# Strassen weight blocks re-laid out: block sums partly formed by an accumulating DMA, signs of the seven-product scheme changed, SBUF pools re-divided

A Trainium2 kernel in Tile, reviewed for correctness before it was run.

## The reference

~~~python
import math
import jax, jax.numpy as jnp
from jax import lax
import numpy as np
D_MODEL = 2048
BATCH = 1
SEQ = 512
DEPTH = 1
CONV_WIDTH = D_MODEL // 2
CONV_KERNEL = 31
POOL_WIDTH = D_MODEL // 2
POOL_WINDOWS = (2, 4, 8, 16)
N_POOL_GROUPS = len(POOL_WINDOWS)
POOL_GROUP = POOL_WIDTH // N_POOL_GROUPS
POOL_OUT_GROUP = D_MODEL // N_POOL_GROUPS
MAX_WINDOW = max(POOL_WINDOWS)
N_BRANCHES = 2
IN_COLS = 2 * CONV_WIDTH + POOL_WIDTH + N_BRANCHES * D_MODEL
FFN_HIDDEN = int(math.ceil(8 * D_MODEL / 3 / 256)) * 256
DEEPNORM_ALPHA = (2.0 * DEPTH) ** 0.25
DEEPNORM_BETA = (8.0 * DEPTH) ** -0.25
LN_EPS = 1e-5
kernel_name = "hybrid_conv_pool_gated_deepnorm"
def layer_norm(x, g, b):
    xf = x.astype(jnp.float32)
    mu = jnp.mean(xf, axis=-1, keepdims=True)
    xc = xf - mu
    var = jnp.mean(xc * xc, axis=-1, keepdims=True)
    y = xc * lax.rsqrt(var + LN_EPS) * g.astype(jnp.float32) + b.astype(jnp.float32)
    return y.astype(x.dtype)
def conformer_conv_branch(u_glu, dw_kernel, dw_bias, ln_g, ln_b, w_conv_out):
    a, gate = jnp.split(u_glu, 2, axis=-1)
    u = a * jax.nn.sigmoid(gate)
    u = lax.conv_general_dilated(
        u, dw_kernel[:, None, :].astype(u.dtype),
        window_strides=(1,), padding=[(CONV_KERNEL - 1, 0)],
        dimension_numbers=("NWC", "WIO", "NWC"),
        feature_group_count=CONV_WIDTH) + dw_bias
    u = layer_norm(u, ln_g, ln_b)
    u = jax.nn.silu(u)
    return jnp.einsum("bsc,cd->bsd", u, w_conv_out)
def multiscale_pool_branch(u, w_pool, pool_scale):
    B, S, _ = u.shape
    ug = u.reshape(B, S, N_POOL_GROUPS, POOL_GROUP).astype(jnp.float32)
    cs = jnp.cumsum(ug, axis=1)
    cs_pad = jnp.concatenate(
        [jnp.zeros((B, MAX_WINDOW, N_POOL_GROUPS, POOL_GROUP), jnp.float32), cs], axis=1)
    pos = jnp.arange(S, dtype=jnp.float32)[None, :, None]
    pooled = []
    for i, w in enumerate(POOL_WINDOWS):
        lagged = lax.dynamic_slice_in_dim(cs_pad[:, :, i], MAX_WINDOW - w, S, axis=1)
        count = jnp.minimum(pos + 1.0, float(w))
        mean = (cs[:, :, i] - lagged) / count
        pooled.append(mean - ug[:, :, i])
    pooled = jnp.stack(pooled, axis=2).astype(u.dtype)
    y = jnp.einsum("bsgc,gcd->bsgd", pooled, w_pool)
    return y.reshape(B, S, D_MODEL) * pool_scale
def setup_inputs(seed: int = 0) -> dict:
    key = jax.random.key(seed)
    ks = jax.random.split(key, 17)
    L, D = DEPTH, D_MODEL
    f32 = jnp.float32
    nrm = lambda k, shape, s: jax.random.normal(k, shape, f32) * s
    return {
        "x": jax.random.normal(ks[0], (BATCH, SEQ, D), f32),
        "w_in": nrm(ks[1], (L, D, IN_COLS), D ** -0.5),
        "dw_kernel": nrm(ks[2], (L, CONV_KERNEL, CONV_WIDTH), CONV_KERNEL ** -0.5),
        "dw_bias": nrm(ks[3], (L, CONV_WIDTH), 0.02),
        "conv_ln_g": 1.0 + nrm(ks[4], (L, CONV_WIDTH), 0.02),
        "conv_ln_b": nrm(ks[5], (L, CONV_WIDTH), 0.02),
        "w_conv_out": nrm(ks[6], (L, CONV_WIDTH, D), CONV_WIDTH ** -0.5),
        "w_pool": nrm(ks[7], (L, N_POOL_GROUPS, POOL_GROUP, POOL_OUT_GROUP), POOL_GROUP ** -0.5),
        "pool_scale": 1.0 + nrm(ks[8], (L, D), 0.02),
        "w_out": nrm(ks[9], (L, D, D), D ** -0.5 * DEEPNORM_BETA),
        "ln1_g": 1.0 + nrm(ks[10], (L, D), 0.02),
        "ln1_b": nrm(ks[11], (L, D), 0.02),
        "w_ffn_in": nrm(ks[12], (L, D, 2 * FFN_HIDDEN), D ** -0.5),
        "w_ffn_out": nrm(ks[13], (L, FFN_HIDDEN, D), FFN_HIDDEN ** -0.5 * DEEPNORM_BETA),
        "ln2_g": 1.0 + nrm(ks[14], (L, D), 0.02),
        "ln2_b": nrm(ks[15], (L, D), 0.02),
    }
def reference(x, w_in, dw_kernel, dw_bias, conv_ln_g, conv_ln_b, w_conv_out,
              w_pool, pool_scale, w_out, ln1_g, ln1_b, w_ffn_in, w_ffn_out,
              ln2_g, ln2_b):
    h = x
    c0 = 2 * CONV_WIDTH
    c1 = c0 + POOL_WIDTH
    for l in range(DEPTH):
        proj = jnp.einsum("bsd,de->bse", h, w_in[l])
        u_conv = proj[..., :c0]
        u_pool = proj[..., c0:c1]
        gates = jax.nn.sigmoid(proj[..., c1:])
        g_conv, g_pool = jnp.split(gates, N_BRANCHES, axis=-1)
        y_conv = conformer_conv_branch(u_conv, dw_kernel[l], dw_bias[l],
                                       conv_ln_g[l], conv_ln_b[l], w_conv_out[l])
        y_pool = multiscale_pool_branch(u_pool, w_pool[l], pool_scale[l])
        merged = g_conv * y_conv + g_pool * y_pool
        mix = jnp.einsum("bsd,de->bse", merged, w_out[l])
        h = layer_norm(DEEPNORM_ALPHA * h + mix, ln1_g[l], ln1_b[l])
        gu = jnp.einsum("bsd,df->bsf", h, w_ffn_in[l])
        g, up = jnp.split(gu, 2, axis=-1)
        f = jnp.einsum("bsf,fd->bsd", jax.nn.silu(g) * up, w_ffn_out[l])
        h = layer_norm(DEEPNORM_ALPHA * h + f, ln2_g[l], ln2_b[l])
    return h
_first_inputs = setup_inputs
def setup_inputs(seed=0):
    import zlib
    import numpy as np
    out = dict(_first_inputs(seed))
    spreads = {}
    factors = {'dw_bias': 8.0,
     'conv_ln_g': 8.0,
     'conv_ln_b': 8.0,
     'pool_scale': 8.0,
     'ln1_g': 2.75,
     'ln1_b': 2.788,
     'ln2_g': 2.782,
     'ln2_b': 2.75}
    for name, (base, spread) in spreads.items():
        noise = np.random.default_rng([zlib.crc32(name.encode()), seed]).standard_normal(out[name].shape)
        drawn = base * np.exp(spread * noise) if base else spread * noise
        out[name] = __import__('jax').numpy.asarray(drawn.astype(out[name].dtype))
    for name, factor in factors.items():
        out[name] = (out[name] * factor).astype(out[name].dtype)
    return out
_narrow_inputs = setup_inputs
def setup_inputs(seed=0):
    out = dict(_narrow_inputs(seed))
    wider = {'conv_ln_g': 4.59, 'conv_ln_b': 4.26, 'pool_scale': 3.69, 'ln2_g': 3.12, 'ln2_b': 3.13}
    for name, times in wider.items():
        mean = out[name].mean()
        out[name] = (mean + times * (out[name] - mean)).astype(out[name].dtype)
    return out
_drawn_inputs = setup_inputs
def setup_inputs(seed=0):
    import zlib
    import numpy as np
    out = dict(_drawn_inputs(seed))
    spreads = {}
    factors = {}
    for name, (base, spread) in spreads.items():
        noise = np.random.default_rng([zlib.crc32(name.encode()), seed]).standard_normal(out[name].shape)
        drawn = base * np.exp(spread * noise) if base else spread * noise
        out[name] = __import__('jax').numpy.asarray(drawn.astype(out[name].dtype))
    for name, factor in factors.items():
        out[name] = (out[name] * factor).astype(out[name].dtype)
    return out
~~~

## The kernel before

This version passed the check below.

~~~python
from contextlib import ExitStack
import numpy as np
import concourse.bass as bass
import concourse.tile as tile
from concourse import mybir
from concourse._compat import with_exitstack
from concourse.masks import make_identity
F32 = mybir.dt.float32
F32R = mybir.dt.float32r
I32 = mybir.dt.int32
AF = mybir.ActivationFunctionType
ALU = mybir.AluOpType
PSUM = bass.MemoryType.PSUM
DRAM = bass.MemoryType.DRAM
P = 128
D = 2048
S = 512
H = S // 2
CW = 1024
TAPS = 31
HID = 5632
WINDOWS = (2, 4, 8, 16)
ALPHA = 2.0 ** 0.25
EPS = 1e-5
KT = D // P
TB = S // P
NCH = D // 512
NSUB = HID // 256
FO_RUNS = (5, 5, 5, 5, 2)
EARLY = 3
PLAIN = 3
TAPS_AHEAD = 6
C_DW = 0
C_DWB = C_DW + 8 * TAPS
C_CG = C_DWB + 8
C_CB = C_CG + 8
C_PS = C_CB + 8
C_G1 = C_PS + 16
C_B1 = C_G1 + 16
C_RC = C_B1 + 16
C_END = C_RC + 4 * 16
@with_exitstack
def block_kernel(ctx, tc, xT, x, w1, wgs, wpool, wconv, wout, wfs, wfo, prm, rows, out):
    nc = tc.nc
    const = ctx.enter_context(tc.tile_pool(name="const", bufs=1))
    dp = ctx.enter_context(tc.tile_pool(name="pairs", bufs=46))
    up = ctx.enter_context(tc.tile_pool(name="units", bufs=10))
    small = ctx.enter_context(tc.tile_pool(name="small", bufs=3))
    dram = ctx.enter_context(tc.tile_pool(name="dram", bufs=1, space=DRAM))
    pp = ctx.enter_context(tc.tile_pool(name="ps", bufs=8, space=PSUM))
    def pair(dt=F32, shape=(2, 512)):
        return dp.tile([P, *shape], dt, tag="d", name="d")
    def unit(dt=F32, shape=(512,)):
        return up.tile([P, *shape], dt, tag="u", name="u")
    def bank():
        return pp.tile([P, 512], F32, tag="ps", name="ps")
    ident = const.tile([P, P], F32, name="ident")
    make_identity(nc, ident)
    pr = const.tile([P, C_END], F32, name="pr")
    def col(c):
        return pr[:, c:c + 1]
    def f32(t):
        return t.bitcast(F32)
    def split_into(hi, lo, src, engine=None):
        nc.scalar.copy(hi, src)
        (engine or nc.vector).tensor_tensor(lo, src, f32(hi), op=ALU.subtract)
    def split(src, engine=None):
        shape = src.shape[1:]
        hi, lo = pair(F32R, shape), pair(F32R, shape)
        split_into(hi, lo, src, engine)
        return hi, lo
    def halves(ts):
        return [t[:, i, :] for t in ts for i in range(2)]
    blocks = []
    def stretch(ap, *lead):
        at = len(blocks)
        blocks.extend(ap[lead + (g,)] for g in range(ap.shape[len(lead)]))
        return at
    use = {}
    for g in range(4):
        use["glu", g] = stretch(w1, g)
    for g in range(PLAIN):
        use["gate", g] = stretch(w1, 4 + g)
    strassen = []
    strassen_order = [8, 9] + list(range(PLAIN, 8))
    for i, g in enumerate(strassen_order):
        use["gate", g] = stretch(wgs, i)
    strassen.append(range(use["gate", strassen_order[0]], len(blocks)))
    for g in range(4):
        use["yc", g] = stretch(wconv, g)
        use["yp", g] = stretch(wpool, g)
    for c in range(2):
        use["out", c] = stretch(wout, c)
    for i in range(2):
        for c in (2, 3):
            use["out", c, i] = stretch(wout, c)
    for s in range(EARLY):
        use["fe", s] = len(blocks)
        blocks.extend(wfs[s, g, 0] for g in range(4))
    for s in range(NSUB):
        use["fs", s] = stretch(wfs, s)
    strassen.append(range(use["fs", 0], len(blocks)))
    g0 = 0
    for r, n in enumerate(FO_RUNS):
        for c in range(NCH):
            use["fo", r, c] = len(blocks)
            blocks.extend(wfo[c, g] for g in range(g0, g0 + n))
        g0 += n
    def in_strassen(n):
        return any(n in r for r in strassen)
    raw, ready = {}, {}
    AHEAD_DMA, AHEAD = 3, 2
    def load(n):
        if n < len(blocks) and n not in raw:
            src = blocks[n]
            if in_strassen(n):
                ts = [pair(shape=(2, 2, 256)) for _ in range(2)]
                for i in range(2):
                    nc.sync.dma_start(ts[i], src[i])
                raw[n] = ts
                return
            t = pair(shape=src.shape[1:])
            for k in (0, 1) if n == 0 else (slice(0, 2),):
                nc.sync.dma_start(t[:, k], src[:, k])
            raw[n] = t
    def prepare(n):
        if n >= len(blocks) or n in ready:
            return
        load(n)
        t = raw[n]
        raw[n] = None
        if in_strassen(n):
            ready[n] = combine(t, 0 <= n - use["fs", 0] < 4 * EARLY)
            return
        hi, lo = pair(F32R, t.shape[1:]), pair(F32R, t.shape[1:])
        for k in range(2) if n == 0 else (slice(0, 2),):
            split_into(hi[:, k], lo[:, k], t[:, k])
        ready[n] = hi, lo
    def combine(t, early):
        b1, b2 = t
        b11, b21, b12, b22 = b1[:, 0], b1[:, 1], b2[:, 0], b2[:, 1]
        t1, t4, t3, t2 = b11, b21, b12, unit(shape=(2, 256))
        sub = lambda o, p, q: nc.vector.tensor_tensor(o, p, q, op=ALU.subtract)
        if not early:
            h1, l1 = split(b1)
        sub(t1, b12, b11)
        sub(t3, b22, b12)
        sub(t2, b22, t1)
        sub(t4, b21, t2)
        h2, l2 = unit(F32R, (2, 256)), unit(F32R, (2, 256))
        split_into(h2, l2, t2)
        h3, l3 = split(b2)
        h4, l4 = split(b1)
        ops = {6: (h2, l2), 7: (h3[:, 0], l3[:, 0]), 3: (h3[:, 1], l3[:, 1]),
               5: (h4[:, 0], l4[:, 0]), 4: (h4[:, 1], l4[:, 1])}
        if not early:
            ops.update({1: (h1[:, 0], l1[:, 0]), 2: (h1[:, 1], l1[:, 1])})
        return ops
    background = []
    per_step = [TAPS_AHEAD]
    def weights(n):
        s = in_strassen(n)
        ahead = 1 if s or in_strassen(n + 1) else 4 if n >= use["fo", len(FO_RUNS) - 2, NCH - 1] else AHEAD
        for i in range(ahead + 1):
            prepare(n + i)
        for i in range(ahead + 1, ahead + 1 + (1 if s else AHEAD_DMA)):
            load(n + i)
            if in_strassen(n + i):
                break
        for _ in range(min(per_step[0], len(background))):
            background.pop(0)()
        return ready.pop(n)
    def flush():
        while background:
            background.pop(0)()
    def spread(items, n):
        return [items[i * len(items) // n:(i + 1) * len(items) // n] for i in range(n)]
    def channel_major(at, n_blocks, hi, lo, ps=None, half=None, during=()):
        ps = ps or [bank() for _ in range(4)]
        sl = slice(0, 512) if half is None else slice(H * half, H * half + H)
        during = spread(during, n_blocks)
        for g in range(n_blocks):
            for f in during[g]:
                f()
            wh, wl = weights(at + g)
            for k in range(2):
                kt = 2 * g + k
                for c in range(4):
                    cs = slice(c * P, (c + 1) * P)
                    first = g == 0 and k == 0
                    last = g == n_blocks - 1 and k == 1
                    o = ps[c][:, sl]
                    nc.tensor.matmul(o, lhsT=wh[:, k, cs], rhs=hi[kt], start=first, stop=False)
                    nc.tensor.matmul(o, lhsT=wh[:, k, cs], rhs=lo[kt], start=False, stop=False)
                    nc.tensor.matmul(o, lhsT=wl[:, k, cs], rhs=hi[kt], start=False, stop=last)
        return ps
    def position_major(at, n_blocks, hi, lo, tbs, during=()):
        ps = {t: bank() for t in tbs}
        during = spread(during, n_blocks)
        for g in range(n_blocks):
            for f in during[g]:
                f()
            wh, wl = weights(at + g)
            for k in range(2):
                kt = 2 * g + k
                for t in tbs:
                    ts = slice(t * P, (t + 1) * P)
                    first = g == 0 and k == 0
                    last = g == n_blocks - 1 and k == 1
                    nc.tensor.matmul(ps[t], lhsT=hi[kt][:, ts], rhs=wh[:, k, :], start=first, stop=False)
                    nc.tensor.matmul(ps[t], lhsT=hi[kt][:, ts], rhs=wl[:, k, :], start=False, stop=False)
                    nc.tensor.matmul(ps[t], lhsT=lo[kt][:, ts], rhs=wh[:, k, :], start=False, stop=last)
        return ps
    def mean_rstd(stats):
        mv = small.tile([P, 2], F32, name="mv")
        nc.vector.bn_aggr(mv, stats)
        v = small.tile([P, 1], F32, name="v")
        nc.vector.tensor_scalar(v, mv[:, 1:2], EPS, None, op0=ALU.add)
        i = small.tile([P, 1], I32, name="i")
        nc.vector.tensor_scalar(i, v.bitcast(I32), 1, None, op0=ALU.logical_shift_right)
        vs = small.tile([P, 3], F32, name="vs")
        for k, f in enumerate((64.0, 16.0, 4.0)):
            nc.vector.tensor_scalar(vs[:, k:k + 1], v, f, None, op0=ALU.mult)
        y = small.tile([P, 1], F32, name="y")
        nc.vector.tensor_scalar(y.bitcast(I32), i, -1.0, float(0x5F3759DF - (3 << 23) - (1 << 31)),
                                op0=ALU.mult, op1=ALU.add)
        for k in range(3):
            t = small.tile([P, 1], F32, name="t")
            nc.vector.scalar_tensor_tensor(t, y, vs[:, k:k + 1], y, op0=ALU.mult, op1=ALU.mult)
            y2 = small.tile([P, 1], F32, name="y")
            nc.vector.scalar_tensor_tensor(y2, t, -3.0, y, op0=ALU.add, op1=ALU.mult)
            y = y2
        return mv[:, 0:1], y
    xh, xl, x_raw = [], [], []
    def load_x(g):
        t = pair()
        for k in (0, 1) if g == 0 else (slice(0, 2),):
            nc.scalar.dma_start(t[:, k], xT[:, 2 * g:2 * g + 2][:, k])
        x_raw.append(t)
    def split_x(g):
        if g == 5:
            nc.scalar.dma_start(pr, prm)
        while len(x_raw) < min(KT // 2, g + 3):
            load_x(len(x_raw))
        h, l = pair(F32R), pair(F32R)
        for k in (0, 1) if g == 0 else (slice(0, 2),):
            if g == 0:
                nc.vector.tensor_copy(h[:, k], x_raw[g][:, k])
            else:
                nc.scalar.copy(h[:, k], x_raw[g][:, k])
            nc.vector.tensor_tensor(l[:, k], x_raw[g][:, k], f32(h[:, k]), op=ALU.subtract)
        xh.extend(halves([h]))
        xl.extend(halves([l]))
    def conv_taps(u, c):
        u, acc = u
        def first():
            nc.scalar.activation(acc, u, AF.Identity, scale=col(C_DW + c * TAPS + TAPS - 1), bias=col(C_DWB + c))
        def tap(s):
            nc.vector.scalar_tensor_tensor(acc[:, s:], u[:, :S - s], col(C_DW + c * TAPS + TAPS - 1 - s),
                                           acc[:, s:], op0=ALU.mult, op1=ALU.add)
        background.append(first)
        for s in range(1, TAPS):
            background.append(lambda s=s: tap(s))
    warm = small.tile([P, 1], F32, name="warm")
    nc.gpsimd.memset(warm, 0.0)
    nc.scalar.activation(warm, warm, AF.Sigmoid)
    load_x(0)
    load(0)
    load(1)
    conv = []
    for g in range(4):
        ps = channel_major(use["glu", g], 8, xh, xl, during=[lambda i=i: split_x(i) for i in range(8)] if g == 0 else ())
        u, acc = pair(), pair()
        for i in range(2):
            sg = unit()
            nc.scalar.activation(sg, ps[2 + i], AF.Sigmoid)
            nc.vector.tensor_tensor(u[:, i], ps[i], sg, op=ALU.mult)
            conv_taps((u[:, i], acc[:, i]), 2 * g + i)
        conv.extend(halves([acc]))
    gates = [[dram.tile([P, 2, 512], F32, name=f"gate{g}_{i}") for i in range(2)] for g in range(10)]
    acts = [dram.tile([P, 2, 512], F32, name=f"conv{i}") for i in range(4)]
    def take(t):
        r = pair()
        nc.sync.dma_start(r, t)
        return r
    pooled = {}
    def pool_pair(i):
        w = WINDOWS[i]
        state = []
        def start():
            u = take(gates[8 + i // 2][i % 2])
            state[:] = u, 1, u
        def double():
            s, q, u = state
            n = pair()
            nc.vector.tensor_tensor(n[:, :, q:], s[:, :, q:], s[:, :, :S - q], op=ALU.add)
            nc.vector.tensor_copy(n[:, :, :q], s[:, :, :q])
            state[:] = n, 2 * q, u
        def finish():
            s, _, u = state
            for k in range(2):
                nc.vector.tensor_tensor(s[:, k, :w - 1], s[:, k, :w - 1],
                                        pr[:, C_RC + 16 * i:C_RC + 16 * i + w - 1], op=ALU.mult)
            nc.vector.scalar_tensor_tensor(s, s, 1.0 / w, u, op0=ALU.mult, op1=ALU.subtract)
            pooled[i] = [halves([t]) for t in split(s)]
        return [start] + [double] * (w.bit_length() - 1) + [finish]
    normed = {}
    def norm_conv(t):
        ts = slice(t * P, (t + 1) * P)
        b2 = [bank(), bank()]
        st = small.tile([P, 2, 6], F32, name="cst")
        for h in range(2):
            for c in range(4):
                nc.tensor.transpose(b2[h][:, c * P:(c + 1) * P], conv[4 * h + c][:, ts], ident)
            nc.vector.bn_stats(st[:, h, :], b2[h])
        mu, rs = mean_rstd(st)
        nm = small.tile([P, 1], F32, name="nm")
        nc.vector.scalar_tensor_tensor(nm, mu, -1.0, rs, op0=ALU.mult, op1=ALU.mult)
        for h in range(2):
            if t % 2 == 0:
                normed[t // 2, h] = pair()
            nc.scalar.activation(normed[t // 2, h][:, t % 2], b2[h], AF.Identity, bias=nm, scale=rs)
    def swish(c):
        s = pair()
        for i in range(2):
            b = bank()
            ks = slice((2 * c + i) % 4 * P, (2 * c + i) % 4 * P + P)
            for t in range(TB):
                nc.tensor.transpose(b[:, t * P:(t + 1) * P], normed[t // 2, c // 2][:, t % 2, ks], ident)
            nc.scalar.activation(s[:, i], b, AF.Silu, bias=col(C_CB + 2 * c + i), scale=col(C_CG + 2 * c + i))
        nc.gpsimd.dma_start(acts[c], s)
    sums_x, raw_x = {}, {}
    def load_sum_x(i):
        if i not in raw_x:
            raw_x[i] = pair(), pair()
            for j, r in zip((i, i + 4), raw_x[i]):
                nc.scalar.dma_start(r, xT[:, 2 * j:2 * j + 2])
    def sum_x(i):
        load_sum_x(i)
        r1, r2 = raw_x.pop(i)
        a11, a21, a12, a22 = (r[:, :, H * h:H * h + H] for r in (r1, r2) for h in range(2))
        for o, a, b, op in ((a22, a21, a22, ALU.add), (a21, a11, a21, ALU.subtract),
                            (a11, a22, a11, ALU.subtract), (a12, a12, a11, ALU.subtract)):
            nc.vector.tensor_tensor(o, a, b, op=op)
        sums_x[i] = split(r1), split(r2)
    def operand_x(n, g, j):
        if n in (1, 2, 4):
            kt, at = 2 * g + j + (0 if n == 1 else 8), (H if n == 4 else 0)
            return (t[kt][:, at:at + H] for t in (xh, xl))
        r, at = {6: (0, 0), 7: (0, H), 3: (1, 0), 5: (1, H)}[n]
        return (t[:, j, at:at + H] for t in sums_x[g][r])
    def products(ns, w, g, ps, operand):
        for n in ns:
            wh, wl = w[n]
            for j in range(2):
                h, l = operand(n, g, j)
                for p in range(2):
                    cs = slice(p * P, (p + 1) * P)
                    o = ps[n][:, p * H:(p + 1) * H]
                    first, last = g == 0 and j == 0 and p == 0, g == 3 and j == 1 and p == 1
                    nc.tensor.matmul(o, lhsT=wh[:, j, cs], rhs=h, start=first, stop=False)
                    nc.tensor.matmul(o, lhsT=wh[:, j, cs], rhs=l, start=False, stop=False)
                    nc.tensor.matmul(o, lhsT=wl[:, j, cs], rhs=h, start=False, stop=last)
    def add(o, p, q):
        nc.vector.tensor_tensor(o, p, q, op=ALU.add)
    during = [()] * PLAIN
    during[PLAIN - 1] = [
        lambda: (flush(), norm_conv(0), norm_conv(1)),
        lambda: (norm_conv(2), norm_conv(3), load_sum_x(0)),
        lambda: (swish(0), swish(1), load_sum_x(1)), lambda: (swish(2), swish(3), sum_x(0)),
        lambda: (load_sum_x(2), sum_x(1)), lambda: (load_sum_x(3), sum_x(2)), lambda: sum_x(3), lambda: None]
    for g in range(PLAIN):
        pg = channel_major(use["gate", g], 8, xh, xl, during=during[g])
        for i in range(2):
            m = pair()
            for k in range(2):
                nc.scalar.activation(m[:, k], pg[2 * i + k], AF.Sigmoid)
            nc.gpsimd.dma_start(gates[g][i], m)
    taken = {}
    def strassen_gates(s, during=()):
        ns = (1, 2, 6, 7, 3, 5, 4)
        ps = {n: bank() for n in ns}
        during = spread(during, 4)
        for g in range(4):
            for f in during[g]:
                f()
            products(ns, weights(use["gate", s] + g), g, ps, operand_x)
        a, b, c11, c12 = (unit() for _ in range(4))
        nc.scalar.copy(a, ps[1])
        add(c11, ps[2], a)
        add(a, ps[6], a)
        add(b, ps[7], a)
        add(c12, ps[3], a)
        add(c12, ps[5], c12)
        add(a, ps[5], b)
        add(b, ps[4], b)
        for t, i, h in ((c11, 0, 0), (c12, 1, 0), (a, 1, 1), (b, 0, 1)):
            if s < 8:
                nc.scalar.activation(t, t, AF.Sigmoid)
            nc.gpsimd.dma_start(gates[s][i][:, :, h * H:h * H + H], t.rearrange("p (k s) -> p k s", k=2))
    def take_gate(g):
        taken["gate", g] = [take(gates[g][i]) for i in range(2)]
    ah, al = [], []
    def take_act_conv(c):
        taken["conv", c] = take(acts[c])
    def split_act_conv(c):
        h, l = split(taken["conv", c])
        ah.extend(halves([h]))
        al.extend(halves([l]))
    last = (lambda: None, lambda: take_act_conv(0), lambda: (split_act_conv(0), take_act_conv(1)),
            lambda: (split_act_conv(1), take_act_conv(2)))
    for s in strassen_order:
        strassen_gates(s, last if s == strassen_order[-1] else ())
    mh, ml = [], []
    for g in range(4):
        during = [lambda: take_gate(g), lambda: None, lambda: take_gate(4 + g), lambda: None]
        if g == 0:
            during[:2] = lambda: (split_act_conv(2), take_act_conv(3)), lambda: (split_act_conv(3), take_gate(g))
        pools = spread(pool_pair(g), 3) + [[]]
        during = [lambda d=d, fs=fs: [f() for f in [d] + fs] for d, fs in zip(during, pools)]
        pc = channel_major(use["yc", g], 4, ah, al, during=during)
        for c, m in enumerate(halves(taken["gate", g])):
            nc.vector.tensor_tensor(m, pc[c], m, op=ALU.mult)
        py = channel_major(use["yp", g], 1, *pooled[g])
        for c, m in enumerate(halves(taken["gate", 4 + g])):
            nc.vector.scalar_tensor_tensor(m, py[c], col(C_PS + 4 * g + c), m, op0=ALU.mult, op1=ALU.mult)
        for m, mc in zip(taken["gate", 4 + g], taken["gate", g]):
            nc.vector.tensor_tensor(m, m, mc, op=ALU.add)
            h, l = split(m)
            mh.extend(halves([h]))
            ml.extend(halves([l]))
    hp = {}
    kept = [[dram.tile([P, 2, 512], F32, name=f"kept{t}_{i}") for i in range(2)] for t in range(TB)]
    st1 = [const.tile([P, NCH, 6], F32, name=f"st1_{t}") for t in range(TB)]
    def load_residual(i):
        for t in range(TB):
            r = pair()
            nc.scalar.dma_start(r, x[t * P:(t + 1) * P, i * 1024:(i + 1) * 1024].rearrange("p (c n) -> p c n", c=2))
            hp[t, 2 * i], hp[t, 2 * i + 1] = halves([r])
            hp[t, "pair", i] = r
    def residual(t, c, ps):
        nc.vector.scalar_tensor_tensor(hp[t, c], hp[t, c], ALPHA, ps, op0=ALU.mult, op1=ALU.add)
        nc.vector.bn_stats(st1[t][:, c, :], hp[t, c])
    af, ahi, alo = {}, {}, {}
    def norm1(t):
        mr = []
        half, at = t // 2, t % 2 * P
        def stats():
            mr.extend(mean_rstd(st1[t]))
        def chunk(c):
            nc.vector.tensor_scalar(hp[t, c], hp[t, c], mr[0], mr[1], op0=ALU.subtract, op1=ALU.mult)
            b = bank()
            for k in range(4):
                ks = slice(k * P, (k + 1) * P)
                nc.tensor.transpose(b[:, ks], hp[t, c][:, ks], ident)
            parts = half == 0 or c > 1
            if t % 2 == 0:
                af[half, c] = pair(shape=(4, H))
                if parts:
                    ahi[half, c], alo[half, c] = pair(F32R, (4, H)), pair(F32R, (4, H))
            h4 = af[half, c][:, :, at:at + P]
            if c % 2:
                for k in range(4):
                    kt = 4 * c + k
                    nc.scalar.activation(h4[:, k], b[:, k * P:(k + 1) * P], AF.Identity,
                                         bias=col(C_B1 + kt), scale=col(C_G1 + kt))
            else:
                g, beta = (pr[:, a + 4 * c:a + 4 * c + 4].unsqueeze(2).broadcast_to([P, 4, P]) for a in (C_G1, C_B1))
                nc.vector.tensor_tensor(h4, b.rearrange("p (k s) -> p k s", k=4), g, op=ALU.mult)
                nc.vector.tensor_tensor(h4, h4, beta, op=ALU.add)
            if parts:
                hi, lo = (a[half, c][:, :, at:at + P] for a in (ahi, alo))
                nc.scalar.copy(hi, h4)
                nc.gpsimd.tensor_tensor(lo, h4, f32(hi), op=ALU.subtract)
            if c % 2:
                nc.gpsimd.dma_start(kept[t][c // 2], hp[t, "pair", c // 2])
        return [stats] + [lambda c=c: chunk(c) for c in range(NCH)]
    load_residual(0)
    for c in range(2):
        ps = position_major(use["out", c], 8, mh, ml, range(TB))
        if c == 0:
            load_residual(1)
        for t in range(TB):
            residual(t, c, ps[t])
    for i in range(2):
        for c in (2, 3):
            ps = position_major(use["out", c, i], 8, mh, ml, (2 * i, 2 * i + 1), during=norm1(c - 2) if i else ())
            for t in (2 * i, 2 * i + 1):
                residual(t, c, ps[t])
    spilled = [dram.tile([P, 2, 512], F32, name=f"act{s}") for s in range(NSUB)]
    sums = {}
    def sum_s(i):
        a11, a12, a21, a22 = (0, i), (0, i + 2), (1, i), (1, i + 2)
        def step(n, o, a, b, op):
            nc.vector.tensor_tensor(af[o], af[a], af[b], op=op)
            sums[n, i] = split(af[o], nc.gpsimd)
        return [lambda: step(1, a22, a21, a22, ALU.add), lambda: step(3, a21, a11, a21, ALU.subtract),
                lambda: step(2, a11, a22, a11, ALU.subtract), lambda: step(4, a12, a12, a11, ALU.subtract)]
    def operand(n, g, j):
        i, k = (2 * g + j) // 4, (2 * g + j) % 4
        if n in (1, 2, 4):
            half, shift = {1: (0, 0), 2: (0, 2), 4: (1, 2)}[n]
            h, l = ahi[half, i + shift], alo[half, i + shift]
        else:
            h, l = sums[{3: 4, 5: 1, 6: 2, 7: 3}[n], i]
        return h[:, k], l[:, k]
    def gate1(ps, a, c11):
        nc.scalar.copy(a, ps[1])
        add(c11, ps[2], a)
        nc.scalar.activation(c11, c11, AF.Silu)
    early = {}
    def first_products(s, during):
        ps = {n: bank() for n in (1, 2)}
        during = spread(during, 4)
        for g in range(4):
            for f in during[g]:
                f()
            h, l = weights(use["fe", s] + g)
            products((1, 2), {1: (h[:, 0], l[:, 0]), 2: (h[:, 1], l[:, 1])}, g, ps, operand)
        early[s] = pair()
        gate1(ps, early[s][:, 0], early[s][:, 1])
    def strassen_ffn(s, during=()):
        ns = (6, 7, 3, 5, 4) if s < EARLY else (1, 2, 6, 7, 3, 5, 4)
        ps = {n: bank() for n in ns}
        during = spread(during, 4)
        for g in range(4):
            for f in during[g]:
                f()
            products(ns, weights(use["fs", s] + g), g, ps, operand)
        b, c12 = unit(), unit()
        if s < EARLY:
            a, c11 = early[s][:, 0], early[s][:, 1]
        else:
            a, c11 = unit(), unit()
            gate1(ps, a, c11)
        add(a, ps[6], a)
        add(b, ps[7], a)
        add(c12, ps[3], a)
        add(c12, ps[5], c12)
        nc.vector.tensor_tensor(c11, c11, c12, op=ALU.mult)
        add(a, ps[5], b)
        add(b, ps[4], b)
        nc.scalar.activation(b, b, AF.Silu)
        nc.vector.tensor_tensor(b, b, a, op=ALU.mult)
        for i, t in enumerate((c11, b)):
            nc.gpsimd.dma_start(spilled[s][:, :, i * H:(i + 1) * H], t.rearrange("p (k s) -> p k s", k=2))
    for s, fs in enumerate(spread(norm1(2) + norm1(3) + sum_s(0) + sum_s(1), EARLY)):
        first_products(s, fs)
    act = {}
    def take_act(s):
        if s in act or s >= NSUB:
            return
        t = pair()
        nc.sync.dma_start(t, spilled[s])
        act[s] = t
    def split_act(s):
        take_act(s)
        h, l = split(act[s])
        act[s] = halves([h]), halves([l])
    for s in range(NSUB):
        strassen_ffn(s, (lambda: None, lambda: None, lambda: take_act(0), lambda: split_act(0)) if s == NSUB - 1 else ())
    st2 = [const.tile([P, NCH, 6], F32, name=f"st2_{t}") for t in range(TB)]
    def row(i, c):
        t = pair()
        for k in range(2):
            nc.sync.dma_start(t[:, k], rows[i, 2 * c + k].broadcast_to([P, 512]))
        return t
    g1, b1 = {}, {}
    def restore(t, i):
        if i not in g1:
            g1[i], b1[i] = row(0, i), row(1, i)
        r = pair()
        nc.sync.dma_start(r, kept[t][i])
        nc.vector.tensor_tensor(r, r, g1[i], op=ALU.mult)
        nc.vector.tensor_tensor(r, r, b1[i], op=ALU.add)
        h = hp[t, "pair", i]
        nc.vector.scalar_tensor_tensor(h, r, ALPHA, h, op0=ALU.mult, op1=ALU.add)
    def accumulate(r, t, c, ps):
        if r == 0:
            if c % 2 == 0:
                hp[t, "pair", c // 2] = pair()
                hp[t, c], hp[t, c + 1] = halves([hp[t, "pair", c // 2]])
            nc.scalar.copy(hp[t, c], ps)
        else:
            nc.vector.tensor_tensor(hp[t, c], hp[t, c], ps, op=ALU.add)
        if r == len(FO_RUNS) - 1:
            nc.vector.bn_stats(st2[t][:, c, :], hp[t, c])
    def norm2(t):
        mr = []
        def stats():
            mu, rs = mean_rstd(st2[t])
            nm = small.tile([P, 1], F32, name="nm")
            if t == TB - 1:
                nc.vector.tensor_scalar(nm, mu, -1.0, None, op0=ALU.mult)
            else:
                nc.vector.scalar_tensor_tensor(nm, mu, -1.0, rs, op0=ALU.mult, op1=ALU.mult)
            mr.extend((mu, rs, nm))
        def chunk(c):
            mu, rs, nm = mr
            z = hp[t, c]
            g, b = g2[c // 2][:, c % 2], b2[c // 2][:, c % 2]
            if t == TB - 1 or t == TB - 2 and c > 1:
                if t == TB - 1 and c > 1:
                    nc.scalar.activation(z, z, AF.Identity, bias=nm)
                    nc.gpsimd.tensor_tensor(z, z, g, op=ALU.mult)
                else:
                    nc.vector.scalar_tensor_tensor(z, z, mu, g, op0=ALU.subtract, op1=ALU.mult)
                nc.vector.scalar_tensor_tensor(z, z, rs, b, op0=ALU.mult, op1=ALU.add)
            else:
                nc.scalar.activation(z, z, AF.Identity, bias=nm, scale=rs)
                nc.gpsimd.tensor_tensor(z, z, g, op=ALU.mult)
                nc.gpsimd.tensor_tensor(z, z, b, op=ALU.add)
            (nc.scalar if c % 2 else nc.sync).dma_start(out[t * P:(t + 1) * P, c * 512:(c + 1) * 512], z)
        return [stats] + [lambda c=c: chunk(c) for c in range(NCH)]
    g0 = 0
    for r, n in enumerate(FO_RUNS[:-1]):
        for c in range(NCH):
            during = []
            if c == 0 and r == 0:
                during = [lambda s=s: split_act(s) for s in range(1, n)]
            elif c >= NCH - 2:
                nxt = range(g0 + n, g0 + n + FO_RUNS[r + 1])
                m = len(nxt) // 2
                during = [lambda s=s: split_act(s) for s in (nxt[m:] if c == NCH - 1 else nxt[:m])]
            elif r in (1, 2):
                during = [lambda t=t, c=c: restore(t, r - 1) for t in (2 * c, 2 * c + 1)]
            ps = {t: bank() for t in range(TB)}
            steps = spread(during, n)
            for g in range(n):
                for f in steps[g]:
                    f()
                wh, wl = weights(use["fo", r, c] + g)
                hi, lo = act[g0 + g]
                for k in range(2):
                    for t in range(TB):
                        ts = slice(t * P, (t + 1) * P)
                        first, last = g == 0 and k == 0, g == n - 1 and k == 1
                        nc.tensor.matmul(ps[t], lhsT=hi[k][:, ts], rhs=wh[:, k, :], start=first, stop=False)
                        nc.tensor.matmul(ps[t], lhsT=hi[k][:, ts], rhs=wl[:, k, :], start=False, stop=False)
                        nc.tensor.matmul(ps[t], lhsT=lo[k][:, ts], rhs=wh[:, k, :], start=False, stop=last)
            for t in range(TB):
                accumulate(r, t, c, ps[t])
        g0 += n
        if r == len(FO_RUNS) - 3:
            g2, b2 = ([row(i, k) for k in range(2)] for i in (2, 3))
    r = len(FO_RUNS) - 1
    w = {}
    due = [()] * NCH
    for t in range(TB):
        ts = slice(t * P, (t + 1) * P)
        for c in range(NCH):
            b = bank()
            for g in range(FO_RUNS[r]):
                if (c, g) not in w:
                    w[c, g] = weights(use["fo", r, c] + g)
                wh, wl = w[c, g]
                hi, lo = act[g0 + g]
                for k in range(2):
                    first, last = g == 0 and k == 0, g == FO_RUNS[r] - 1 and k == 1
                    nc.tensor.matmul(b, lhsT=hi[k][:, ts], rhs=wh[:, k], start=first, stop=False)
                    nc.tensor.matmul(b, lhsT=hi[k][:, ts], rhs=wl[:, k], start=False, stop=False)
                    nc.tensor.matmul(b, lhsT=lo[k][:, ts], rhs=wh[:, k], start=False, stop=last)
            accumulate(r, t, c, b)
            for f in due[c]:
                f()
        due = spread(norm2(t), NCH)
    for fs in due:
        for f in fs:
            f()
def _granules(w, cols):
    k = w.shape[0]
    w = w.reshape(k // 256, 2, P, w.shape[1])
    return np.stack([w[..., c].transpose(0, 2, 1, 3) for c in cols])
def _strassen_granules(w):
    w = w.reshape(2, 4, 2, P, *w.shape[1:])
    return w.transpose(5, 1, 4, 3, 0, 2, 6)
def _by_tile(v):
    return v.reshape(-1, P).T
def kernel(x, w_in, dw_kernel, dw_bias, conv_ln_g, conv_ln_b, w_conv_out, w_pool, pool_scale, w_out,
           ln1_g, ln1_b, w_ffn_in, w_ffn_out, ln2_g, ln2_b):
    import concourse.bacc as bacc
    from concourse.bass_utils import run_bass_kernel_spmd
    x2 = np.asarray(x)[0]
    r = lambda at, n: np.arange(at, at + n)
    runs = lambda at, n: [r(at + 512 * i, 512) for i in range(n)]
    pairs = lambda at, n, shift: [np.concatenate((r(at + 256 * i, 256), r(at + shift + 256 * i, 256))) for i in range(n)]
    gate_runs = runs(3 * CW, 8)
    prm = np.zeros((P, C_END), np.float32)
    prm[:, C_DW:C_DWB] = np.asarray(dw_kernel)[0].T.reshape(8, P, TAPS).transpose(1, 0, 2).reshape(P, 8 * TAPS)
    for at, v in ((C_DWB, dw_bias), (C_CG, conv_ln_g), (C_CB, conv_ln_b), (C_PS, pool_scale),
                  (C_G1, ln1_g), (C_B1, ln1_b)):
        v = _by_tile(np.asarray(v)[0])
        prm[:, at:at + v.shape[1]] = v
    for i, w in enumerate(WINDOWS):
        prm[:, C_RC + 16 * i:C_RC + 16 * i + w - 1] = w / np.arange(1, w, dtype=np.float32)
    arrays = {
        "xT": x2.T.reshape(KT, P, S).transpose(1, 0, 2),
        "x": x2,
        "w1": _granules(np.asarray(w_in)[0], pairs(0, 4, CW) + gate_runs[:PLAIN]),
        "wgs": np.concatenate([_strassen_granules(np.asarray(w_in)[0][:, c].reshape(D, 2, 1, 256)) for c in runs(2 * CW, 2) + gate_runs[PLAIN:]]),
        "wpool": np.stack([_granules(w, runs(0, 1))[0] for w in np.asarray(w_pool)[0]]),
        "wconv": _granules(np.asarray(w_conv_out)[0], runs(0, 4)),
        "wout": _granules(np.asarray(w_out)[0], runs(0, 4)),
        "wfs": _strassen_granules(np.asarray(w_ffn_in)[0].reshape(D, 2, NSUB, 256)),
        "wfo": _granules(np.asarray(w_ffn_out)[0], runs(0, 4)),
        "prm": prm,
        "rows": np.stack([np.asarray(v)[0] for v in (ln1_g, ln1_b, ln2_g, ln2_b)]).reshape(4, NCH, 1, 512),
    }
    arrays = {n: np.ascontiguousarray(a) for n, a in arrays.items()}
    nc = bacc.Bacc("TRN2", target_bir_lowering=False, num_devices=1)
    args = {n: nc.dram_tensor(n, a.shape, mybir.dt.from_np(a.dtype), kind="ExternalInput").ap()
            for n, a in arrays.items()}
    out = nc.dram_tensor("out", (S, D), F32, kind="ExternalOutput").ap()
    with tile.TileContext(nc) as tc:
        block_kernel(tc, out=out, **args)
    r = run_bass_kernel_spmd(nc, [arrays], core_ids=[0])
    return r.results[0]["out"].reshape(1, S, D)
~~~

## The change

The change takes Vector work out of preparing the Strassen weight blocks. Two of the four weight sums are formed by a GpSimd DMA that adds the broadcast block w12 onto w22 and w11 as they arrive, so only two Vector additions remain. The signs of the activation sums and of the output combination are altered so that every weight combination is a plain sum. The host layout is reordered to match, a pool of three-block tiles holds the unsummed blocks, and the pair and unit pools are cut back to make room.

~~~diff
--- before.py
+++ after.py
@@ -42,17 +42,20 @@
 @with_exitstack
 def block_kernel(ctx, tc, xT, x, w1, wgs, wpool, wconv, wout, wfs, wfo, prm, rows, out):
     nc = tc.nc
     const = ctx.enter_context(tc.tile_pool(name="const", bufs=1))
-    dp = ctx.enter_context(tc.tile_pool(name="pairs", bufs=46))
-    up = ctx.enter_context(tc.tile_pool(name="units", bufs=10))
+    dp = ctx.enter_context(tc.tile_pool(name="pairs", bufs=40))
+    tp = ctx.enter_context(tc.tile_pool(name="triples", bufs=6))
+    up = ctx.enter_context(tc.tile_pool(name="units", bufs=5))
     small = ctx.enter_context(tc.tile_pool(name="small", bufs=3))
     dram = ctx.enter_context(tc.tile_pool(name="dram", bufs=1, space=DRAM))
     pp = ctx.enter_context(tc.tile_pool(name="ps", bufs=8, space=PSUM))
     def pair(dt=F32, shape=(2, 512)):
         return dp.tile([P, *shape], dt, tag="d", name="d")
     def unit(dt=F32, shape=(512,)):
         return up.tile([P, *shape], dt, tag="u", name="u")
+    def triple(dt=F32):
+        return tp.tile([P, 3, 2, 256], dt, tag="w3", name="w3")
     def bank():
         return pp.tile([P, 512], F32, tag="ps", name="ps")
     ident = const.tile([P, P], F32, name="ident")
     make_identity(nc, ident)
@@ -95,9 +98,9 @@
         for c in (2, 3):
             use["out", c, i] = stretch(wout, c)
     for s in range(EARLY):
         use["fe", s] = len(blocks)
-        blocks.extend(wfs[s, g, 0] for g in range(4))
+        blocks.extend(wfs[s, g, :, 2:4] for g in range(4))
     for s in range(NSUB):
         use["fs", s] = stretch(wfs, s)
     strassen.append(range(use["fs", 0], len(blocks)))
     g0 = 0
@@ -113,12 +116,13 @@
     def load(n):
         if n < len(blocks) and n not in raw:
             src = blocks[n]
             if in_strassen(n):
-                ts = [pair(shape=(2, 2, 256)) for _ in range(2)]
-                for i in range(2):
-                    nc.sync.dma_start(ts[i], src[i])
-                raw[n] = ts
+                w3, t31 = triple(), pair(shape=(2, 2, 256))
+                nc.sync.dma_start(t31, src[:, 1::2])
+                nc.gpsimd.dma_start(t31, src[:, 0:1].broadcast_to([P, 2, 2, 256]), accum_op=ALU.add)
+                nc.sync.dma_start(w3, src[:, 1:])
+                raw[n] = w3, t31
                 return
             t = pair(shape=src.shape[1:])
             for k in (0, 1) if n == 0 else (slice(0, 2),):
                 nc.sync.dma_start(t[:, k], src[:, k])
@@ -135,27 +139,25 @@
         hi, lo = pair(F32R, t.shape[1:]), pair(F32R, t.shape[1:])
         for k in range(2) if n == 0 else (slice(0, 2),):
             split_into(hi[:, k], lo[:, k], t[:, k])
         ready[n] = hi, lo
+    def add(o, p, q):
+        nc.vector.tensor_tensor(o, p, q, op=ALU.add)
+    def sub(o, p, q):
+        nc.vector.tensor_tensor(o, p, q, op=ALU.subtract)
     def combine(t, early):
-        b1, b2 = t
-        b11, b21, b12, b22 = b1[:, 0], b1[:, 1], b2[:, 0], b2[:, 1]
-        t1, t4, t3, t2 = b11, b21, b12, unit(shape=(2, 256))
-        sub = lambda o, p, q: nc.vector.tensor_tensor(o, p, q, op=ALU.subtract)
-        if not early:
-            h1, l1 = split(b1)
-        sub(t1, b12, b11)
-        sub(t3, b22, b12)
-        sub(t2, b22, t1)
-        sub(t4, b21, t2)
-        h2, l2 = unit(F32R, (2, 256)), unit(F32R, (2, 256))
-        split_into(h2, l2, t2)
-        h3, l3 = split(b2)
-        h4, l4 = split(b1)
-        ops = {6: (h2, l2), 7: (h3[:, 0], l3[:, 0]), 3: (h3[:, 1], l3[:, 1]),
-               5: (h4[:, 0], l4[:, 0]), 4: (h4[:, 1], l4[:, 1])}
-        if not early:
-            ops.update({1: (h1[:, 0], l1[:, 0]), 2: (h1[:, 1], l1[:, 1])})
+        w3, t31 = t
+        w22, w21 = w3[:, 0], w3[:, 1]
+        t24 = pair(shape=(2, 2, 256))
+        add(t24[:, 0], t31[:, 1], w22)
+        add(t24[:, 1], t24[:, 0], w21)
+        h2, l2 = split(t24)
+        h1, l1 = split(t31)
+        h3, l3 = triple(F32R), triple(F32R)
+        n3 = 1 if early else 3
+        split_into(h3[:, :n3], l3[:, :n3], w3[:, :n3])
+        ops = {6: (h2[:, 0], l2[:, 0]), 4: (h2[:, 1], l2[:, 1]), 7: (h1[:, 0], l1[:, 0]), 5: (h1[:, 1], l1[:, 1])}
+        ops.update({n: (h3[:, i], l3[:, i]) for i, n in enumerate((3, 2, 1)[:n3])})
         return ops
     background = []
     per_step = [TAPS_AHEAD]
     def weights(n):
@@ -338,10 +340,10 @@
     def sum_x(i):
         load_sum_x(i)
         r1, r2 = raw_x.pop(i)
         a11, a21, a12, a22 = (r[:, :, H * h:H * h + H] for r in (r1, r2) for h in range(2))
-        for o, a, b, op in ((a22, a21, a22, ALU.add), (a21, a11, a21, ALU.subtract),
-                            (a11, a22, a11, ALU.subtract), (a12, a12, a11, ALU.subtract)):
+        for o, a, b, op in ((a22, a21, a22, ALU.subtract), (a21, a21, a11, ALU.subtract),
+                            (a11, a11, a22, ALU.subtract), (a12, a12, a11, ALU.subtract)):
             nc.vector.tensor_tensor(o, a, b, op=op)
         sums_x[i] = split(r1), split(r2)
     def operand_x(n, g, j):
         if n in (1, 2, 4):
@@ -360,10 +362,8 @@
                     first, last = g == 0 and j == 0 and p == 0, g == 3 and j == 1 and p == 1
                     nc.tensor.matmul(o, lhsT=wh[:, j, cs], rhs=h, start=first, stop=False)
                     nc.tensor.matmul(o, lhsT=wh[:, j, cs], rhs=l, start=False, stop=False)
                     nc.tensor.matmul(o, lhsT=wl[:, j, cs], rhs=h, start=False, stop=last)
-    def add(o, p, q):
-        nc.vector.tensor_tensor(o, p, q, op=ALU.add)
     during = [()] * PLAIN
     during[PLAIN - 1] = [
         lambda: (flush(), norm_conv(0), norm_conv(1)),
         lambda: (norm_conv(2), norm_conv(3), load_sum_x(0)),
@@ -387,14 +387,14 @@
             products(ns, weights(use["gate", s] + g), g, ps, operand_x)
         a, b, c11, c12 = (unit() for _ in range(4))
         nc.scalar.copy(a, ps[1])
         add(c11, ps[2], a)
-        add(a, ps[6], a)
+        sub(a, ps[6], a)
         add(b, ps[7], a)
         add(c12, ps[3], a)
         add(c12, ps[5], c12)
         add(a, ps[5], b)
-        add(b, ps[4], b)
+        sub(b, ps[4], b)
         for t, i, h in ((c11, 0, 0), (c12, 1, 0), (a, 1, 1), (b, 0, 1)):
             if s < 8:
                 nc.scalar.activation(t, t, AF.Sigmoid)
             nc.gpsimd.dma_start(gates[s][i][:, :, h * H:h * H + H], t.rearrange("p (k s) -> p k s", k=2))
@@ -493,10 +493,10 @@
         a11, a12, a21, a22 = (0, i), (0, i + 2), (1, i), (1, i + 2)
         def step(n, o, a, b, op):
             nc.vector.tensor_tensor(af[o], af[a], af[b], op=op)
             sums[n, i] = split(af[o], nc.gpsimd)
-        return [lambda: step(1, a22, a21, a22, ALU.add), lambda: step(3, a21, a11, a21, ALU.subtract),
-                lambda: step(2, a11, a22, a11, ALU.subtract), lambda: step(4, a12, a12, a11, ALU.subtract)]
+        return [lambda: step(1, a22, a21, a22, ALU.subtract), lambda: step(3, a21, a21, a11, ALU.subtract),
+                lambda: step(2, a11, a11, a22, ALU.subtract), lambda: step(4, a12, a12, a11, ALU.subtract)]
     def operand(n, g, j):
         i, k = (2 * g + j) // 4, (2 * g + j) % 4
         if n in (1, 2, 4):
             half, shift = {1: (0, 0), 2: (0, 2), 4: (1, 2)}[n]
@@ -515,9 +515,9 @@
         for g in range(4):
             for f in during[g]:
                 f()
             h, l = weights(use["fe", s] + g)
-            products((1, 2), {1: (h[:, 0], l[:, 0]), 2: (h[:, 1], l[:, 1])}, g, ps, operand)
+            products((1, 2), {1: (h[:, 1], l[:, 1]), 2: (h[:, 0], l[:, 0])}, g, ps, operand)
         early[s] = pair()
         gate1(ps, early[s][:, 0], early[s][:, 1])
     def strassen_ffn(s, during=()):
         ns = (6, 7, 3, 5, 4) if s < EARLY else (1, 2, 6, 7, 3, 5, 4)
@@ -532,15 +532,15 @@
             a, c11 = early[s][:, 0], early[s][:, 1]
         else:
             a, c11 = unit(), unit()
             gate1(ps, a, c11)
-        add(a, ps[6], a)
+        sub(a, ps[6], a)
         add(b, ps[7], a)
         add(c12, ps[3], a)
         add(c12, ps[5], c12)
         nc.vector.tensor_tensor(c11, c11, c12, op=ALU.mult)
         add(a, ps[5], b)
-        add(b, ps[4], b)
+        sub(b, ps[4], b)
         nc.scalar.activation(b, b, AF.Silu)
         nc.vector.tensor_tensor(b, b, a, op=ALU.mult)
         for i, t in enumerate((c11, b)):
             nc.gpsimd.dma_start(spilled[s][:, :, i * H:(i + 1) * H], t.rearrange("p (k s) -> p k s", k=2))
@@ -671,10 +671,10 @@
     k = w.shape[0]
     w = w.reshape(k // 256, 2, P, w.shape[1])
     return np.stack([w[..., c].transpose(0, 2, 1, 3) for c in cols])
 def _strassen_granules(w):
-    w = w.reshape(2, 4, 2, P, *w.shape[1:])
-    return w.transpose(5, 1, 4, 3, 0, 2, 6)
+    w = w.reshape(2, 4, 2, P, *w.shape[1:]).transpose(5, 1, 3, 0, 4, 2, 6)
+    return np.stack([w[:, :, :, k, c] for k, c in ((0, 1), (1, 1), (1, 0), (0, 0))], axis=3)
 def _by_tile(v):
     return v.reshape(-1, P).T
 def kernel(x, w_in, dw_kernel, dw_bias, conv_ln_g, conv_ln_b, w_conv_out, w_pool, pool_scale, w_out,
            ln1_g, ln1_b, w_ffn_in, w_ffn_out, ln2_g, ln2_b):
~~~

## The check

The check is the build for the chip, then a run in the instruction-level simulator with its race detector on. The run must end, and the outputs must be finite and agree with the reference within bounds. The ways it can end:

A. it passes
B. a data race: two accesses to the same memory (SBUF, PSUM or DRAM) that nothing orders, a PSUM bank conflict among them
C. a semaphore race: a wait that different increments can meet, or an increment or clear that is not ordered with a wait and can change what the wait sees
D. deadlock or hang: instructions wait on each other for ever, whether the build finds the cycle, the simulator stops, or the run times out
E. NaN or inf turns up in an output or on the way
F. wrong values: finite, but they differ from the reference by more than the check allows
G. a read of memory that was never written or still holds another tile's data, or an access out of bounds
H. the build refuses the kernel: no space, an operand or instruction that the hardware rules do not allow, or a check of the builder such as low-precision accumulation
I. the chip stops the program with an error

## The review, before the run

**Layout.** `_strassen_granules` now yields (N, g, P, 4, j, 256) in the order w12, w22, w21, w11.
- `src[:, 1::2]` picks w22 and w11, and the broadcast add turns them into t3 = w22+w12 and t1 = w11+w12.
- `src[:, 1:]` gives `w3` = w22, w21, w11, so the keys `(3, 2, 1)[:n3]` match.
- The early blocks take `2:4` = w21, w11, and `first_products` swaps its indices to suit.

**Algebra.** S1 = a21−a22, S3 = a21−a11, S2 = a11−a21+a22, S4 = a12−S2. t2 = w11+w12+w22 and t4 = t2+w21.
- U = P6−P1. P3+U+P5 reduces to a11·w12+a12·w22.
- P7+U+P5 reduces to a21·w12+a22·w22.
- P4−(P7+U) reduces to a21·w11+a22·w21.
- `sum_x`, `sum_s`, the gate tail and the FFN tail all carry the same signs. Numerics keep the same hi/lo split.

**DMA order.** The first load of `t31` is on `nc.sync` and the add is on `nc.gpsimd`. They write the same tile, so Tile orders them and then the Vector readers. The Trainium skill's DMA page allows accumulation only from GpSimd, which is where it is issued. Each destination element is named once; only the source repeats.

**Uninitialised reads.** For early blocks, `h3[:, 1:]` is never written, and `ops` never exposes it.

**Pair slots (40).**
- Gates: 16 for x, 16 for sums, 4 for block n, then t31, h2, l2, h1, l1, which is 41 in code order. The last one waits for block n's matmuls. Those need nothing later, so this is a stall and not a cycle.
- Second `out` pass with `norm1(0)`: 16 mh/ml, 6 hp and 12 af/ahi/alo leave 6 slots. Weights need at least 5 (three raws plus hi and lo).
- FFN: 12+16+3 persistent plus 9 makes exactly 40.
- `fo`: run 3 with four blocks ahead reaches 37 in code order.

**Triples (6).** Block n holds h3 and l3, block n+1 holds w3, h3 and l3, and n+2 holds w3, so six suffice.

**Units (5).** An evacuation needs at most four, and they are freed by stores and Vector operations that do not depend on later units.

**PSUM.** At most seven banks of eight per Strassen stage, as before.

**SBUF space.** This place deserves the least trust. Per partition, before:
- 46 pairs × 4096 + 10 units × 2048 = 208896 bytes.
- `ident` 512 and `pr` 384×4 = 1536.
- Eight statistics tiles × 96 = 768.
- `small`: nine tags, three buffers, padded to 32 bytes, about 960.
- Total about 212672 bytes.

The Trainium skill's SBUF page gives 224 KiB less a 16 KiB descriptor scratch, about 208 KiB = 212992 bytes. Against that figure the old kernel fits with roughly 320 bytes to spare.

After:
- 40 × 4096 = 163840.
- `bufs=6` triples × 6144 (3·2·256·4) = 36864.
- 5 × 2048 = 10240.
- Sum 210944, which is 2048 more than before.

Adding `ident` and `pr` reaches exactly 212992. The statistics tiles and `small` then have nothing left, and the total is about 214720, some 1.7 KiB over. Leaving out all padding saves under 700 bytes and does not change the result.

All the pools are entered on one `ExitStack` and stay open to the end, so none can share space with another. The scratch stays reserved, and the kernel issues GpSimd DMAs. The cut frees 24 KiB of pairs and 10 KiB of units but spends 36 KiB on triples. Four units instead of five would have kept the old total.

The remaining doubt is whether the allocator's real limit is a little above 208 KiB. If it is, nothing else found would stop the kernel.

Chances: A 0.22, B 0.02, C 0.01, D 0.06, E 0.01, F 0.03, G 0.01, H 0.63, I 0.01.

Forecast: H.

## The result

The version was refused by the build.

~~~text
ValueError: Not enough space for pool "units" with 10 kb per partition, max_allocated=0 in MemoryType.SB. There was 9.09375 kb per partition left
  Pool allocated at kernel.py:48
  line 715, in kernel: block_kernel(tc, out=out, **args)
~~~

## The repair

A later version passed the same check. Against the failing version:

~~~diff
--- before.py
+++ after.py
@@ -45,7 +45,7 @@
     const = ctx.enter_context(tc.tile_pool(name="const", bufs=1))
     dp = ctx.enter_context(tc.tile_pool(name="pairs", bufs=40))
     tp = ctx.enter_context(tc.tile_pool(name="triples", bufs=6))
-    up = ctx.enter_context(tc.tile_pool(name="units", bufs=5))
+    up = ctx.enter_context(tc.tile_pool(name="units", bufs=4))
     small = ctx.enter_context(tc.tile_pool(name="small", bufs=3))
     dram = ctx.enter_context(tc.tile_pool(name="dram", bufs=1, space=DRAM))
     pp = ctx.enter_context(tc.tile_pool(name="ps", bufs=8, space=PSUM))
~~~

## Why

The pools ask for more bytes per partition than SBUF has left. The lines at fault are the three pool sizes taken together: `name="pairs", bufs=40`, `name="triples", bufs=6` and `name="units", bufs=5`.

**What the change moved.**
- A pair is 2·512·4 = 4096 bytes. Going from 46 to 40 frees 24 KiB.
- A unit is 512·4 = 2048 bytes. Going from 10 to 5 frees 10 KiB.
- A triple is 3·2·256·4 = 6144 bytes. Six of them take 36 KiB.
- The net effect is 2 KiB more than before. The earlier version passed with 184 + 20 KiB in pairs and units. This one asks for 160 + 36 + 10 = 206 KiB.

**How the message comes about.** The message names line 48, which is `up = ctx.enter_context(tc.tile_pool(name="units", bufs=5))`. The pools opened above it are `const`, `pairs` and `triples`.
- `pairs` and `triples` take 196 KiB.
- `const` holds `ident` (512 bytes), `pr` (384·4 = 1536) and eight statistics tiles of 96 bytes. That is 2816 bytes, or 2.75 KiB.
- From 208 KiB, 208 − 196 − 2.75 = 9.25 KiB remain. The tool reports 9.09375, which is 160 bytes less.
- `units` wants 10 KiB and is refused by 0.90625 KiB, or 928 bytes.

The pool `small` opens later. It needs about another 960 bytes: nine tags with three buffers each, padded to 32 bytes. With it the whole shortage is about 1.8 KiB.

All five on-chip SBUF pools are entered on one `ExitStack` and stay open to the end of `block_kernel`. None can reuse another's bytes.

**The repair.** It is one line: `bufs=5` becomes `bufs=4` for `units`. That gives back 2048 bytes, so `units` asks for 8 KiB of the 9.09375. About 1.09 KiB remains, which holds the 960 bytes of `small`. Pairs, triples and units now total 204 KiB, exactly the earlier version's total.

This cures the fault; it does not silence a check. It also has to leave enough slots to run. Each evacuation in `strassen_gates` takes four units (`a, b, c11, c12 = (unit() for _ in range(4))`). In `strassen_ffn` a late step takes four and an early step takes two. The new `combine` takes none; it draws its tiles from `pair` and `triple`. The repaired version passed the same check, so four slots do not deadlock.

**What has nothing to do with it.** The repair leaves untouched the accumulating DMA, the new block order in `_strassen_granules`, the changed signs in `sum_x`, `sum_s` and the evacuations, and the swapped indices in `first_products`. The passing run shows these are sound under the check.

**What stays open.** The 160 bytes between the count and the tool's figure are not accounted for by any line shown; a reservation elsewhere or a slightly lower limit would both fit. The meaning of `max_allocated=0` in the message is not shown either.

## On a chip

No program comes out of the build, so nothing reaches a chip. The limit is a real one all the same: the Trainium skill's SBUF page gives 224 KiB per partition less a 16 KiB descriptor scratch, and this kernel issues GpSimd DMAs whose descriptors live in that scratch. What a layout spilling into it would do is not shown.

## The review in hindsight

The review named both the letter and the cause. The deciding step was to total the pools in bytes before and after: "Sum 210944, which is 2048 more than before", set against an old total that had "roughly 320 bytes to spare". It also found the repair: "Four units instead of five would have kept the old total."

The review did not say which pool the build would refuse. Its sum added the smallest tiles last: "The statistics tiles and `small` then have nothing left". The build refused `units`. The reported 9.09375 KiB fits a count in which the statistics tiles, as part of `const`, were already charged before line 48. Without them, 10 KiB would have remained on a 208 KiB limit.

The doubt it kept, that the real limit might lie "a little above 208 KiB", was not borne out. By the count above, the message leaves about 207.84 KiB for the pools. The passing earlier version could only show that the limit was at least its own total.

## What to carry to other kernels

When a change re-divides pools or adds one, total every pool open at the same time in bytes per partition, before and after, and compare with the version that last fitted. Count the small pools too: here 928 bytes decided the refusal, out of more than 200 KiB. If a rewrite stops drawing tiles from a pool, recount how many slots its remaining users hold at once; the spare slot may be the space that is missing.
